# Start-up SiLU of the conditioning row, its copy in PSUM, and the adaLN row products that read the two

A Trainium2 kernel in raw Bass, reviewed for correctness before it was run.

## The reference

~~~python
import jax, jax.numpy as jnp
from jax import lax
import numpy as np
D_MODEL = 1024
BATCH = 1
SEQ = 256
DEPTH = 2
N_MIXERS = 2
CONV_WIDTH = 3
MLA_HEADS = 8
Q_LORA = 384
KV_LORA = 256
QK_NOPE = 128
QK_ROPE = 64
QK_HEAD = QK_NOPE + QK_ROPE
V_HEAD = 128
ROPE_THETA = 10000.0
ATTN_BLOCK = 128
PEER_HEADS = 8
PEER_KEYS = 128
PEER_EXPERTS = PEER_KEYS * PEER_KEYS
PEER_DKEY = 256
PEER_HALF = PEER_DKEY // 2
PEER_TOPK = 16
PEER_CHUNK = 128
NORM_EPS = 1e-6
kernel_name = "hybrid_shortconv_mla_peer_adaln"
def rms_norm(x, g):
    xf = x.astype(jnp.float32)
    y = xf * lax.rsqrt(jnp.mean(xf * xf, axis=-1, keepdims=True) + NORM_EPS)
    return (y * g.astype(jnp.float32)).astype(x.dtype)
def modulate(x, g, shift, scale):
    return rms_norm(x, g) * (1 + scale[:, None, :]) + shift[:, None, :]
def short_conv_mixer(h, w_in, w_conv, w_out):
    b_gate, c_gate, v = jnp.split(h @ w_in, 3, axis=-1)
    u = c_gate * v
    conv = lax.conv_general_dilated(
        u, w_conv[:, None, :].astype(u.dtype), window_strides=(1,),
        padding=[(CONV_WIDTH - 1, 0)], dimension_numbers=("NWC", "WIO", "NWC"),
        feature_group_count=D_MODEL)
    return (b_gate * conv) @ w_out
def apply_rope(x, cos, sin):
    half = x.shape[-1] // 2
    x1, x2 = x[..., :half], x[..., half:]
    return jnp.concatenate([x1 * cos - x2 * sin, x1 * sin + x2 * cos], axis=-1)
def mla_mixer(h, positions, w_in, q_a_g, kv_a_g, w_qb, w_kvb, q_g, k_g, w_out):
    B, S, _ = h.shape
    q_lat, kv_lat, k_rope = jnp.split(h @ w_in, [Q_LORA, Q_LORA + KV_LORA], axis=-1)
    q = (rms_norm(q_lat, q_a_g) @ w_qb).reshape(B, S, MLA_HEADS, QK_HEAD)
    kv = (rms_norm(kv_lat, kv_a_g) @ w_kvb).reshape(B, S, MLA_HEADS, QK_NOPE + V_HEAD)
    k_nope, v = kv[..., :QK_NOPE], kv[..., QK_NOPE:]
    k = jnp.concatenate(
        [k_nope, jnp.broadcast_to(k_rope[:, :, None, :], (B, S, MLA_HEADS, QK_ROPE))], axis=-1)
    q = rms_norm(q, q_g)
    k = rms_norm(k, k_g)
    inv_freq = ROPE_THETA ** (-jnp.arange(0, QK_ROPE, 2, dtype=jnp.float32) / QK_ROPE)
    ang = positions[..., None].astype(jnp.float32) * inv_freq
    cos = jnp.cos(ang)[:, :, None, :].astype(h.dtype)
    sin = jnp.sin(ang)[:, :, None, :].astype(h.dtype)
    q = jnp.concatenate([q[..., :QK_NOPE], apply_rope(q[..., QK_NOPE:], cos, sin)], axis=-1)
    k = jnp.concatenate([k[..., :QK_NOPE], apply_rope(k[..., QK_NOPE:], cos, sin)], axis=-1)
    scale = QK_HEAD ** -0.5
    outs = []
    for start in range(0, S, ATTN_BLOCK):
        end = start + ATTN_BLOCK
        s = jnp.einsum("bqhd,bkhd->bhqk", q[:, start:end], k[:, :end]).astype(jnp.float32) * scale
        mask = (start + jnp.arange(ATTN_BLOCK))[:, None] >= jnp.arange(end)[None, :]
        p = jax.nn.softmax(jnp.where(mask, s, -jnp.inf), axis=-1).astype(v.dtype)
        outs.append(jnp.einsum("bhqk,bkhd->bqhd", p, v[:, :end]))
    o = jnp.concatenate(outs, axis=1).reshape(B, S, MLA_HEADS * V_HEAD)
    return o @ w_out
def peer_mixer(h, w_q, subkeys, u_tab, v_tab):
    B, S, D = h.shape
    tokens = h.reshape(-1, PEER_CHUNK, D)
    def chunk_fn(xc):
        C = xc.shape[0]
        q = (xc @ w_q).reshape(C, PEER_HEADS, 2, PEER_HALF)
        s = jnp.einsum("chpd,hpnd->chpn", q, subkeys).astype(jnp.float32)
        top_s, top_i = lax.top_k(s, PEER_TOPK)
        cand = top_s[:, :, 0, :, None] + top_s[:, :, 1, None, :]
        best_s, best_pos = lax.top_k(cand.reshape(C, PEER_HEADS, PEER_TOPK * PEER_TOPK), PEER_TOPK)
        ia = jnp.take_along_axis(top_i[:, :, 0], best_pos // PEER_TOPK, axis=-1)
        ib = jnp.take_along_axis(top_i[:, :, 1], best_pos % PEER_TOPK, axis=-1)
        expert = ia * PEER_KEYS + ib
        g = jax.nn.softmax(best_s, axis=-1).astype(xc.dtype)
        act = jax.nn.gelu(jnp.einsum("chkd,cd->chk", u_tab[expert], xc), approximate=False) * g
        return jnp.einsum("chk,chkd->cd", act, v_tab[expert])
    return lax.map(chunk_fn, tokens).reshape(B, S, D)
def setup_inputs(seed: int = 0) -> dict:
    key = jax.random.key(seed)
    ks = jax.random.split(key, 24)
    f32 = jnp.float32
    n_conv = (DEPTH + N_MIXERS - 1) // N_MIXERS
    n_mla = DEPTH // N_MIXERS
    D = D_MODEL
    def nrm(k, shape, std):
        return jax.random.normal(k, shape, f32) * std
    def gain(k, shape):
        return 1.0 + 0.02 * jax.random.normal(k, shape, f32)
    x = jax.random.normal(ks[0], (BATCH, SEQ, D), f32)
    c = jax.random.normal(ks[1], (BATCH, D), f32)
    positions = jnp.broadcast_to(jnp.arange(SEQ, dtype=jnp.int32)[None, :], (BATCH, SEQ))
    return {
        "x": x,
        "c": c,
        "positions": positions,
        "tok_norm": gain(ks[2], (DEPTH, D)),
        "ch_norm": gain(ks[3], (DEPTH, D)),
        "ada_w": nrm(ks[4], (DEPTH, D, 6 * D), 0.5 * D ** -0.5),
        "ada_b": nrm(ks[5], (DEPTH, 6 * D), 0.02),
        "conv_in_w": nrm(ks[6], (n_conv, D, 3 * D), D ** -0.5),
        "conv_w": nrm(ks[7], (n_conv, CONV_WIDTH, D), CONV_WIDTH ** -0.5),
        "conv_out_w": nrm(ks[8], (n_conv, D, D), D ** -0.5),
        "mla_in_w": nrm(ks[9], (n_mla, D, Q_LORA + KV_LORA + QK_ROPE), D ** -0.5),
        "q_a_norm": gain(ks[10], (n_mla, Q_LORA)),
        "kv_a_norm": gain(ks[11], (n_mla, KV_LORA)),
        "q_b_w": nrm(ks[12], (n_mla, Q_LORA, MLA_HEADS * QK_HEAD), Q_LORA ** -0.5),
        "kv_b_w": nrm(ks[13], (n_mla, KV_LORA, MLA_HEADS * (QK_NOPE + V_HEAD)), KV_LORA ** -0.5),
        "q_norm": gain(ks[14], (n_mla, QK_HEAD)),
        "k_norm": gain(ks[15], (n_mla, QK_HEAD)),
        "mla_out_w": nrm(ks[16], (n_mla, MLA_HEADS * V_HEAD, D), (MLA_HEADS * V_HEAD) ** -0.5),
        "peer_q_w": nrm(ks[17], (DEPTH, D, PEER_HEADS * PEER_DKEY), D ** -0.5),
        "peer_subkeys": nrm(ks[18], (DEPTH, PEER_HEADS, 2, PEER_KEYS, PEER_HALF), PEER_HALF ** -0.5),
        "peer_u": nrm(ks[19], (DEPTH, PEER_EXPERTS, D), D ** -0.5),
        "peer_v": nrm(ks[20], (DEPTH, PEER_EXPERTS, D), 0.5),
    }
def reference(x, c, positions, tok_norm, ch_norm, ada_w, ada_b, conv_in_w, conv_w, conv_out_w,
              mla_in_w, q_a_norm, kv_a_norm, q_b_w, kv_b_w, q_norm, k_norm, mla_out_w,
              peer_q_w, peer_subkeys, peer_u, peer_v):
    c_act = jax.nn.silu(c)
    for i in range(DEPTH):
        mod = c_act @ ada_w[i] + ada_b[i]
        sh1, sc1, g1, sh2, sc2, g2 = jnp.split(mod, 6, axis=-1)
        h = modulate(x, tok_norm[i], sh1, sc1)
        j = i // N_MIXERS
        if i % N_MIXERS == 0:
            y = short_conv_mixer(h, conv_in_w[j], conv_w[j], conv_out_w[j])
        else:
            y = mla_mixer(h, positions, mla_in_w[j], q_a_norm[j], kv_a_norm[j], q_b_w[j],
                          kv_b_w[j], q_norm[j], k_norm[j], mla_out_w[j])
        x = x + g1[:, None, :] * y
        h = modulate(x, ch_norm[i], sh2, sc2)
        x = x + g2[:, None, :] * peer_mixer(h, peer_q_w[i], peer_subkeys[i], peer_u[i], peer_v[i])
    return x
_drawn_inputs = setup_inputs
def setup_inputs(seed=0):
    import zlib
    import numpy as np
    out = dict(_drawn_inputs(seed))
    spreads = {}
    factors = {'tok_norm': 3.017,
     'ch_norm': 19.67,
     'q_a_norm': 8.0,
     'kv_a_norm': 8.0,
     'q_norm': 8.0,
     'k_norm': 8.0}
    for name, (base, spread) in spreads.items():
        noise = np.random.default_rng([zlib.crc32(name.encode()), seed]).standard_normal(out[name].shape)
        drawn = base * np.exp(spread * noise) if base else spread * noise
        out[name] = __import__('jax').numpy.asarray(drawn.astype(out[name].dtype))
    for name, factor in factors.items():
        out[name] = (out[name] * factor).astype(out[name].dtype)
    return out
~~~

## The kernel before

This version failed with a data race:

~~~text
RaceCondition: Single-core race (core 0)
READ(bank5) without proper synchronization with prior op WRITE(bank5) which is Activation instruction #1, but this READ is only synchronized with Activation instructions through #0.
Prior Instruction I-6788 : ACT Activation wait:S[constants_landed]>=64 out=[dt.float32@bank5_set:[[1024, 128], [1, 1024]]] in=[dt.float32@crow_set:[[1024, 128], [1, 1024]], 0, 1, 0] func=ActivationFunctionType.Silu  update:S[silu_c_ready]++1
Current Instruction I-6791 : ACT TensorCopy out=[dt.float32@crow_set:[[1024, 128], [1, 1024]]] in=[dt.float32@bank5_set:[[1024, 128], [1, 1024]]] 
~~~

Parts that the change does not touch are left out, as marked.

~~~python
from contextlib import ExitStack
import numpy as np
import concourse.bass as bass
from concourse import mybir
F32 = mybir.dt.float32
F32R = mybir.dt.float32r
BF16 = mybir.dt.bfloat16
F16 = mybir.dt.float16
U32 = mybir.dt.uint32
I32 = mybir.dt.int32
ALU = mybir.AluOpType
ACT = mybir.ActivationFunctionType
AX = mybir.AxisListType
P = 128
D = 1024
KB = D // P
T = 256
TT = T // P
HEADS = 8
Q_LORA, KV_LORA, ROPE, NOPE, VH = 384, 256, 64, 128, 128
HALF_ROPE = ROPE // 2
QB, KVB = Q_LORA // P, KV_LORA // P
KEYS, TOPK = 128, 16
PAIRS = 2 * HEADS
SEL = HEADS * TOPK
EPS = 1e-6
QK_HEAD = NOPE + ROPE
RAW = 4
HI, LO = 4, 2
HI_LEAD = HI - 1
ADA = 4
ADA_FIRST = 40
QUART = KEYS // 4
AHEAD = QUART
GT = 16
DUP = 4
STEPS = ((0, 1), (2,), (3, 4), (5,))
QUAD = 4
CANDS = 64
CAND_ROWS = ((0, 0, 1, 16), (16, 1, 3, 8), (40, 4, 4, 4), (56, 8, 8, 1))
G_SCALE = 2.0 ** 14
NEG = -3.0e38
C_ID, C_ONE, C_MASK = 0, 128, 256
C_HEAD = 640
C_GROUP = C_HEAD + 15
C_FIRST = C_GROUP + 12
C_SPREAD = C_FIRST + 8
C_FREQ = C_SPREAD + 2 * P
C_N = C_FREQ + 1
V_TOK, V_CH, V_ADAB, V_CONV, V_QA, V_KVA, V_QN, V_KN = 0, 16, 32, 128, 152, 155, 157, 160
V_N = 164
STAGES = [("conv_in", 24), ("conv_out", 8), ("sel0", 24), ("ahead0", 24), ("mix0", 192), ("last0", 32),
# ... lines 53 to 63 left out
WIDTHS = {BASE["q_b"] + _j: 2 * Q_LORA for _j in range(6)} | {BASE["k_b"] + _j: 2 * KV_LORA for _j in range(4)}
TWO_PI = 2.0 * np.pi
# ... lines 66 to 68 left out
ROUND = 12582912.0
def program(nc, xT_in, c_in, pos_in, vec_in, con_in, ada_in, pan_in, key_in, iota_in, u_in, v_in, out):
    ctx = ExitStack()
    with ctx:
        def sb(name, shape, dt=F32):
            return ctx.enter_context(nc.sbuf_tensor(name, shape, dt))
        def sem(name):
            return ctx.enter_context(nc.semaphore(name))
# ... lines 77 to 79 left out
        eps = sb("eps", [P, 1])
        crow = sb("crow", [P, D])
        mod = sb("mod", [P, 96])
        ada_sum = sb("ada_sum", [P, 4])
# ... lines 84 to 116 left out
        posi = ring_g[:, 7808:8064].bitcast(I32)
        ada = arena[:, 10240:10240 + ADA * D].rearrange("p (a d) -> p a d", d=D)
        sq = arena[:, 0:2048]
        c_sb = arena[:, 2048:2048 + T]
# ... lines 121 to 158 left out
        banks = lambda b, n: ctx.enter_context(nc.psum_tensor(f"bank{b}", [P, n * 512], F32))
# ... lines 160 to 162 left out
        PAN = ps[0:2]
        STAT = ps[2]
        SC = ps[3:5]
        TR = ps[5:7]
        OV = ps[7]
        YB = ps[2:6]
        GB = ps[6:8]
        BC = [ps[b] for b in (0, 1, 3, 4, 5, 6)]
        silu_c = pair[:]
        u_pad = ps[7][:, 0:T + 2]
        conv_sum = ps[7][:, T + 2:T + 6]
# ... lines 174 to 191 left out
        ada_seen = sem("ada_slot_seen_free")
        s_silu = sem("silu_c_ready")
        x_ready = sem("x_ready")
        sq_ready = sem("squares_ready")
# ... lines 196 to 254 left out
        def ring(stage, j, unroll=0, it=0):
            i = BASE[stage] + j
            step = unroll // RAW * 16
            return i % RAW, i % LO, it * step + 16 * (i // RAW + 1), it * unroll + (i + 1)
        @block.sync
        def _(sp):
            def load(src, index, stage, j, unroll=0, it=0, width=D):
                slot, _, _, n = ring(stage, j, unroll, it)
                sp.wait_ge(lo_done, n)
                sp.dma_start(raw[:, slot, 0:width], src[bass.ds(index, 1), :, 0:width].rearrange("o p n -> p (o n)")
                             ).then_inc(landed[slot], 16)
            def load_panel(stage, j, unroll=0, it=0, width=D):
                load(pan_in, it * unroll + (DENSE[stage] + j), stage, j, unroll, it, width)
            def load_ada(n, row, slot):
                sp.wait_ge(ada_used, n + 1)
                sp.dma_start(ada[:, slot, :], ada_in[bass.ds(row, 1)].rearrange("o p n -> p (o n)")
                             ).then_inc(ada_landed[slot], 16)
            def load_experts(l):
                k0 = KEYS * l
# ... lines 274 to 290 left out
                with sp.Fori(0, 8) as it:
                    for j in range(4):
                        load(v_in, it * 4 + (k0 + 3 * QUART + j), f"last{l}", j, 4, it)
            sp.dma_start(crow[:], c_in.partition_broadcast(P)).then_inc(s_const, 16)
            sp.dma_start(vec[:], vec_in).then_inc(s_const, 16)
            sp.dma_start(xT[:], xT_in).then_inc(s_const, 16)
# ... lines 297 to 337 left out
        def _(pe):
# ... lines 339 to 365 left out
            def wait_split(stage, j, unroll, it):
                slot, lo_slot, _, n = ring(stage, j, unroll, it)
                pe.wait_ge(lo_done, n + RAW)
                return slot, lo_slot
            def u_panel(l, stage, j, unroll, it, nth, bank, halves=None):
                slots = wait_split(stage, j, unroll, it)
# ... lines 372 to 579 left out
        def _(act):
            def split_hi(stage, j, unroll=0, it=0):
                slot, _, count, n = ring(stage, j, unroll, it)
                width = D if unroll else WIDTHS.get(BASE[stage] + j, D)
                act.wait_ge(landed[slot], count)
                act.wait_ge(pan_done, n)
                nc.scalar.copy(w_hi[:, slot, 0:width], raw[:, slot, 0:width]).then_inc(hi_done, 1)
            def split_act(n, c0, width):
                act.wait_ge(f32_ready, n)
                nc.scalar.copy(act_hi[:, c0:c0 + width], lat[:, c0:c0 + width]).then_inc(act_hi_ready, 1)
            def warm(func):
                nc.scalar.activation(warm_to[:], eps[:], func)
# ... lines 592 to 595 left out
            def rms_of(n):
                act.wait_ge(sum_ready, n)
                nc.scalar.activation(rms[:, 0:T], STAT[:, 0:T], ACT.Sqrt, bias=eps[:], scale=1.0 / D
                                     ).then_inc(rms_ready, 1)
            def normalise(n, l, s0):
# ... lines 601 to 607 left out
            def residual_panels(stage):
                warm(ACT.Sqrt)
                for i in range(KB):
# ... lines 611 to 613 left out
                    if i + HI_LEAD < KB:
                        split_hi(stage, i + HI_LEAD)
            def gelu(l, stage, j, unroll, it, bank, slot):
                act.wait_ge(pan_done, ring(stage, j, unroll, it)[3] + HI)
                nc.scalar.activation(ring_g[:, bass.ds(slot * T, T)], bank[:, 0:T], ACT.Gelu).then_inc(pan_read[l], 1)
            def copy_gates(quarter, par, count, token0):
                act.wait_ge(g_done, count + 2)
                g = arena[:, quarter % 2 * QUART * T:(quarter % 2 + 1) * QUART * T].rearrange("p (a t) -> p a t", t=T)
                nc.scalar.copy(g[:, :, bass.ds(token0, GT)], GB[par][:].rearrange("p (t a) -> p a t", a=QUART)
                               ).then_inc(g_read, 1)
            def copy_first(quarter, count, token0):
                act.wait_ge(g_done, count + 2)
                g = arena[:, quarter % 2 * QUART * T:(quarter % 2 + 1) * QUART * T].rearrange("p (a t) -> p a t", t=T)
                for n in range(2):
                    i = nc.scalar.copy(g[:, :, bass.ds(token0 + n * (GT // 2), GT // 2)],
                                       GB[n][:].rearrange("p (t x a) -> p x a t", x=2, a=QUART)[:, 0])
                i.then_inc(g_first, 1)
            def split_weighted(par, count):
                act.wait_ge(w_mul, count)
                nc.scalar.copy(wt_hi[:, par, :], w32[:]).then_inc(wt_hi_ready, 1)
            def peer(l):
                rms_of(2 * l + 2)
# ... lines 636 to 641 left out
                with act.Fori(0, 2) as it:
                    for h in range(4):
                        for j in range(3):
                            i = 3 * h + j
                            split_hi(f"sel{l}", i + HI_LEAD, 12, it)
                            if j < 2:
                                act.wait_ge(pan_done, ring(f"sel{l}", i, 12, it)[3] + HI)
                                nc.scalar.copy(q_sb[:, j, :], PAN[i % 2][:, 0:T]).then_inc(pan_read[l], 1)
                            else:
                                gelu(l, f"sel{l}", i, 12, it, PAN[i % 2], it * 4 + h)
                def ahead_u(j, unroll=0, it=0):
                    split_hi(f"ahead{l}", j + HI_LEAD, unroll, it)
                    gelu(l, f"ahead{l}", j, unroll, it, PAN[j % 2], it * 4 + (HEADS + j))
                for j in range(6):
                    ahead_u(j)
                act.wait_ge(gate_in, l + 1)
                nc.scalar.activation(gate, gate, ACT.Exp).then_inc(gate_exp, 1)
                warm(ACT.Gelu)
                for j in range(6, 10):
                    ahead_u(j)
                for j in range(10, 12):
                    ahead_u(j)
                for t in range(TT):
                    act.wait_ge(idx_done, TT * l + t + 1)
                    i = nc.scalar.mul(g32_t[:, t * P:(t + 1) * P], GB[t][:, 2 * P:3 * P], G_SCALE)
                i.then_inc(gate_copied, 1)
                for t in range(TT):
                    for n, to in enumerate((ia_t, ib_t)):
                        i = nc.scalar.copy(to[:, t * P * DUP:(t + 1) * P * DUP].rearrange("p (t r) -> p t r", r=DUP),
                                           GB[t][:, n * P:(n + 1) * P].unsqueeze(2).broadcast_to([P, P, DUP]))
                i.then_inc(idx_copied, 1)
                for j in range(4):
                    ahead_u(12 + j)
                    copy_gates(0, j % 2, 64 * l + j + 1, j * GT)
                with act.Fori(0, 2) as it:
                    for j in range(4):
                        ahead_u(16 + j, 4, it)
                        for g in STEPS[j]:
                            copy_gates(0, g % 2, it * 6 + (64 * l + 4 + g + 1), (it * 6 + (4 + g)) * GT)
                split_weighted(0, 64 * l + 1)
                for q in range(3):
                    with act.Fori(0, 8) as it:
                        for s in range(2):
                            j = 64 * q + 4 * s
                            split_hi(f"mix{l}", j + HI_LEAD, 8, it)
                            gelu(l, f"mix{l}", j, 8, it, PAN[0], it * 4 + 2 * s)
                            split_hi(f"mix{l}", j + 1 + HI_LEAD, 8, it)
                            split_hi(f"mix{l}", j + 2 + HI_LEAD, 8, it)
                            gelu(l, f"mix{l}", j + 2, 8, it, PAN[1], it * 4 + (2 * s + 1))
                            copy_first(q + 1, it * 2 + (64 * l + 16 * (q + 1) + s + 1), (it * 2 + s) * GT)
                            split_weighted(1 - s, it * 2 + (64 * l + 16 * q + s + 2))
                            split_hi(f"mix{l}", j + 3 + HI_LEAD, 8, it)
                def last_body(it, end):
                    for s in range(2):
                        if not (end and s and l):
                            split_hi(f"last{l}", 2 * s + HI_LEAD, 4, it)
                        if not (end and s):
                            split_weighted(1 - s, it * 2 + (64 * l + 48 + s + 2))
                        if not (end and l):
                            split_hi(f"last{l}", 2 * s + 1 + HI_LEAD, 4, it)
                with act.Fori(0, 7) as it:
                    last_body(it, False)
                last_body(7, True)
                act.wait_ge(pan_done, ring(f"last{l}", 31)[3] + HI)
                for n in range(2):
                    i = nc.scalar.mul(yrow[:, n * 512:(n + 1) * 512], YB[n][:], 1.0 / G_SCALE)
                i.then_inc(y0_copied, 1)
                if l == 0:
                    warm(ACT.Sqrt)
                    for t in range(TT):
                        act.wait_ge(yt_added, 2 * t + 2)
                        squares(t)
            act.sem_inc(g_read, 2)
            act.wait_ge(s_const, 64)
            nc.scalar.activation(silu_c, crow[:], ACT.Silu).then_inc(s_silu, 1)
            for t in range(TT):
                squares(t)
            nc.scalar.copy(crow[:], silu_c)
            act.wait_ge(s_eps, 1)
            warm(ACT.Sqrt)
            rms_of(1)
            for j in range(2):
                split_hi("conv_in", j)
            normalise(1, 0, 0)
            split_hi("conv_in", 2)
            with act.Fori(0, 2) as it:
                for b in range(4):
                    for j in range(3):
                        split_hi("conv_in", 3 * b + j + HI_LEAD, 12, it)
            act.wait_ge(conv_gated, 1)
            for half in range(2):
                c = slice(half * D, (half + 1) * D)
                nc.scalar.copy(act_hi[:, c], act32[:, c]).then_inc(conv_hi, 1)
            residual_panels("conv_out")
            peer(0)
            rms_of(3)
            normalise(3, 1, 0)
            for j in range(7):
                split_hi("mla_in", j + HI_LEAD)
                if j == 3:
                    act.wait_ge(lat_in, 1)
                    nc.scalar.activation(sqn[:, 0:QB * T], lat[:, 0:QB * T], ACT.Square).then_inc(lat_sq, 1)
                if j == 5:
                    act.wait_ge(lat_sum, 1)
                    nc.scalar.activation(rms[:, 0:T], OV[:, 0:T], ACT.Sqrt, bias=eps[:], scale=1.0 / Q_LORA
                                         ).then_inc(lat_rms, 1)
                    act.wait_ge(lat_in, 2)
                    nc.scalar.activation(sqn[:, QB * T:5 * T], lat[:, QB * T:5 * T], ACT.Square).then_inc(lat_sq, 1)
            act.wait_ge(pan_done, ring("mla_in", 6)[3] + HI)
            split_act(1, 0, QB * T)
            act.wait_ge(lat_sum, 2)
            nc.scalar.activation(rms[:, T:2 * T], STAT[:, 0:T], ACT.Sqrt, bias=eps[:], scale=1.0 / KV_LORA
                                 ).then_inc(lat_rms, 1)
            split_act(2, QB * T, KVB * T)
            act.wait_ge(trig_in, 1)
            nc.scalar.activation(sinb, sinb, ACT.Sin)
            nc.scalar.activation(cosb, cosb, ACT.Sin).then_inc(trig, 1)
            warm(ACT.Sqrt)
            for j in range(6):
                split_hi("q_b", j + HI_LEAD)
            for j in range(4):
                split_hi("k_b", j + HI_LEAD)
                if j == 1:
                    act.wait_ge(evac["q_b"], 6 + 2)
                    nc.scalar.activation(sqn, qn, ACT.Square)
                    nc.scalar.activation(sqr, qr, ACT.Square).then_inc(head_sq, 1)
            split_hi("v_b", HI_LEAD)
            act.wait_ge(evac["k_b"], 4 + 2)
            nc.scalar.activation(sqk, kn, ACT.Square)
            nc.scalar.activation(sqkr, kraw, ACT.Square).then_inc(head_sq, 1)
            for i, bank in enumerate((OV, STAT)):
                act.wait_ge(head_sum, i + 1)
                nc.scalar.activation(rms[0:HEADS, i * T:(i + 1) * T], bank[0:HEADS, 0:T], ACT.Sqrt,
                                     bias=eps[0:HEADS], scale=1.0 / QK_HEAD).then_inc(head_rms, 1)
            warm(ACT.Exp)
            split_hi("v_b", 1 + HI_LEAD)
            act.wait_ge(q_rotated, 1)
            for h in range(HEADS):
                z = qz[:, 2 * h * T:(2 * h + 2) * T].rearrange("p (x t) -> p x t", t=T)
                src = rotq.rearrange("p (x i t) -> p x i t", x=2, t=T)[:, :, h // 4, :]
                c = C_GROUP + 4 + h % 4
                n = nc.scalar.activation(z, src, ACT.Copy, scale=con[:, c:c + 1])
            n.then_inc(qz_ready, 1)
            for i in range(HEADS + 3):
                if 2 <= i <= HEADS + 1:
                    act.wait_ge(p_tr, i - 1)
                    nc.scalar.copy(pT[:, i % 2, :], TR[i % 2][:, 0:384]).then_inc(p_copied, 1)
                if i < HEADS:
                    act.wait_ge(s_masked, i + 1)
                    for t, (c0, c1) in enumerate(((0, P), (P, 3 * P))):
                        e = nc.scalar.activation(s_sb[:, i % 3, c0:c1], s_sb[:, i % 3, c0:c1], ACT.Exp,
                                                 bias=smax[:, i % 3, t:t + 1], scale=float(QK_HEAD) ** -0.5,
                                                 accum_out=ssum[:, i % 3, t:t + 1])
                    e.then_inc(p_exp, 1)
                if i >= 3:
                    h = i - 3
                    act.wait_ge(o_done, h + 1)
                    nc.scalar.copy(act_hi[:, h * T:(h + 1) * T], (OV, STAT)[h % 2][:, 0:T]).then_inc(o_hi, 1)
            residual_panels("mla_out")
            peer(1)
        @block.gpsimd
        def _(pool):
            def split_lo(stage, j, unroll=0, it=0):
                slot, lo_slot, _, n = ring(stage, j, unroll, it)
                width = D if unroll else WIDTHS.get(BASE[stage] + j, D)
                pool.wait_ge(hi_done, n)
                pool.wait_ge(pan_done, n + HI - LO)
                pool.tensor_tensor(w_lo[:, lo_slot, 0:width], raw[:, slot, 0:width],
                                   w_hi[:, slot, 0:width].bitcast(F32), ALU.subtract).then_inc(lo_done, 1)
            def select_panels(l):
                with pool.Fori(0, 6) as it:
                    for j in range(4):
                        split_lo(f"sel{l}", j, 4, it)
                with pool.Fori(0, 6) as it:
                    for j in range(4):
                        split_lo(f"ahead{l}", j, 4, it)
                split_lo(f"mix{l}", 0)
            with pool.Fori(0, 2) as it:
                for j in range(12):
                    split_lo("conv_in", j, 12, it)
            with pool.Fori(0, 2) as it:
                for j in range(4):
                    split_lo("conv_out", j, 4, it)
            select_panels(0)
            with pool.Fori(0, 96 - ADA_FIRST) as it:
                pool.wait_ge(ada1_used, it + 1)
                pool.sem_inc(ada_seen, 1)
                pool.dma_start(ada1[:], ada_in[bass.ds(it + ADA_FIRST, 1)].rearrange("o p n -> p (o n)")
                               ).then_inc(ada1_landed, 16)
            pool.wait_ge(lo_done, ring("mla_in", 0)[3] + RAW)
            for j in range(1, 7):
                split_lo("mla_in", j)
            for stage, count in (("q_b", 6), ("k_b", 4), ("v_b", 2)):
                for j in range(count):
                    split_lo(stage, j)
            with pool.Fori(0, 2) as it:
                for j in range(4):
                    split_lo("mla_out", j, 4, it)
            select_panels(1)
        @block.vector
        def _(dve):
            def split_lo(stage, j, unroll=0, it=0):
                slot, lo_slot, _, n = ring(stage, j, unroll, it)
                width = D if unroll else WIDTHS.get(BASE[stage] + j, D)
                dve.wait_ge(hi_done, n)
                dve.wait_ge(pan_done, n + HI - LO)
                dve.tensor_tensor(w_lo[:, lo_slot, 0:width], raw[:, slot, 0:width], w_hi[:, slot, 0:width].bitcast(F32),
                                  ALU.subtract).then_inc(lo_done, 1)
            def split_act(n, c0, width):
                dve.wait_ge(act_hi_ready, n)
                dve.tensor_tensor(act_lo[:, c0:c0 + width], lat[:, c0:c0 + width],
                                  act_hi[:, c0:c0 + width].bitcast(F32), ALU.subtract).then_inc(act_ready, 1)
            def wait_product(stage, j, unroll=0, it=0):
                dve.wait_ge(pan_done, ring(stage, j, unroll, it)[3] + HI)
            def mod_col(l, s):
                return l * 48 + s * KB
            def modulation(col, n, sums=ada_sum):
                dve.drain()
                dve.tensor_tensor(mod[:, bass.ds(col, n)], sums[:, 0:n], vec[:, bass.ds(col + V_ADAB, n)], ALU.add)
                dve.drain()
            def ada_row(row, step, it, j):
                slot = row % ADA
                dve.wait_ge(ada_landed[slot], it * (step // ADA * 16) + 16 * (row // ADA + 1))
                dve.tensor_tensor_reduce(out=ada[:, slot, :], in0=ada[:, slot, :], in1=silu_c, scale=1.0,
                                         scalar=0.0, op0=ALU.mult, op1=ALU.add, accum_out=conv_sum[:, j:j + 1]
                                         ).then_inc(ada_used, 1)
            def ada1_row(n, j):
                dve.wait_ge(ada1_landed, n * 16 + 16)
                dve.tensor_tensor_reduce(out=ada1[:], in0=ada1[:], in1=crow[:], scale=1.0, scalar=0.0, op0=ALU.mult,
                                         op1=ALU.add, accum_out=ada_sum[:, j:j + 1]).then_inc(ada1_used, 1)
            def inverse_rms(n):
                dve.wait_ge(rms_ready, n)
                dve.reciprocal(rstd[:, 0:T], rms[:, 0:T])
            def scale_x(l, g0, s0, release=True):
                sc = mod_col(l, s0 + 1)
                dve.scalar_tensor_tensor(out=gain[:], in0=mod[:, sc:sc + KB], scalar=1.0, in1=vec[:, g0:g0 + KB],
                                         op0=ALU.add, op1=ALU.mult)
                dve.drain()
                for half in range(2):
                    for k in range(half * KB // 2, (half + 1) * KB // 2):
                        c = slice(k * T, (k + 1) * T)
                        dve.scalar_tensor_tensor(out=act32[:, c], in0=xT[:, c], scalar=gain[:, k:k + 1],
                                                 in1=rstd[:, 0:T], op0=ALU.mult, op1=ALU.mult)
                    dve.drain()
                    if release:
                        dve.sem_inc(scaled, 1)
            def normalised_lo(n, l, s0):
                sh = mod_col(l, s0)
                for half in range(2):
                    dve.wait_ge(norm_hi, 2 * n - 1 + half)
                    for k in range(half * KB // 2, (half + 1) * KB // 2):
                        c = slice(k * T, (k + 1) * T)
                        i = dve.scalar_tensor_tensor(out=act_lo[:, c], in0=act32[:, c], scalar=mod[:, sh + k:sh + k + 1],
                                                     in1=act_hi[:, c].bitcast(F32), op0=ALU.add, op1=ALU.subtract)
                    i.then_inc(norm_ready, 1)
            def add_to_x(stage, l, last_count):
                dve.drain()
                dve.sem_inc(evac[stage], 2)
                for j in range(KB):
                    if l == 0:
                        ada_row(32 + j, 0, 0, j % 4)
                    wait_product(stage, j)
                    xk = xT[:, j * T:(j + 1) * T]
                    dve.scalar_tensor_tensor(out=xk, in0=PAN[j % 2][:, 0:T], scalar=mod[:, mod_col(l, 2) + j:mod_col(l, 2) + j + 1],
                                             in1=xk, op0=ALU.mult, op1=ALU.add).then_inc(evac[stage], 1)
                    dve.drain()
                    dve.wait_ge(sq_block, 8 * l + j + 1)
                    sqk = sq[:, j * T:(j + 1) * T]
                    if j == 0:
                        dve.tensor_copy(sq_part, sqk)
                    else:
                        dve.tensor_tensor(sq_part if j < KB - 1 else sq_sum, sq_part, sqk, ALU.add)
                    if l == 0 and j % 4 == 3:
                        modulation(29 + j, 4, conv_sum)
                dve.drain()
                dve.sem_inc(sq_summed, 1)
                dve.sem_inc(x_ready, 1)
            def best_first(sets, release=0):
                for src, vals, _, _ in sets:
                    dve.max(vals[:, 0:8], src)
                dve.drain()
                for src, vals, idx, _ in sets:
                    dve.max_index(idx[:, 0:8], vals[:, 0:8], src)
                for i, (src, vals, _, spare) in enumerate(sets):
                    r = dve.match_replace(spare, vals[:, 0:8], src, NEG)
                    if i % TT == TT - 1 and i < release * TT:
                        r.then_inc(sc_used, 1)
                dve.drain()
# ... lines 930 to 1044 left out
            def add_gates(quarter, nth, token0):
# ... lines 1046 to 1051 left out
                i.then_inc(g_read, 1)
            def weigh(slot, key, count):
                dve.drain()
                dve.wait_ge(g_read, count)
                dve.tensor_tensor(w32[:], ring_g[:, bass.ds(slot * T, 2 * T)], arena[:, bass.ds(key * T, 2 * T)],
                                  ALU.mult).then_inc(w_mul, 1)
            def split_weighted(par, count):
# ... lines 1059 to 1216 left out
                        for x in range(2):
                            dst = (qr, kr)[x5][:, 2 * x * T:(2 * x + 2) * T]
                            src = two(dst) if i == 0 else kraw[:, x * T:(x + 1) * T].unsqueeze(1).broadcast_to([P, 2, T])
                            n = dve.scalar_tensor_tensor(out=two(dst), in0=src, scalar=vec[:, g + 1 + x:g + 2 + x],
                                                         in1=two(b[:]), op0=ALU.mult, op1=ALU.mult)
                    else:
                        p2 = (i - 2) % 4
                        hd = (qn, kn)[x5][:, 2 * p2 * T:2 * (p2 + 1) * T]
                        n = dve.scalar_tensor_tensor(out=hd, in0=hd, scalar=vec[:, g:g + 1], in1=b[:], op0=ALU.mult,
                                                     op1=ALU.mult)
                    n.then_inc(bc_used, 1)
                scaled_heads(0)
                dve.wait_ge(head_rms, 2)
                dve.reciprocal(rstd[0:HEADS, T:2 * T], rms[0:HEADS, T:2 * T]).then_inc(head_rstd, 1)
                dve.drain()
                dve.wait_ge(trig, 1)
                rotate(qr, rotq)
                dve.sem_inc(q_rotated, 1)
                for i in range(1, 5):
                    scaled_heads(i)
                dve.drain()
                rotate(kr, rot)
                for i in range(5, 10):
                    scaled_heads(i)
                dve.drain()
                dve.sem_inc(qk_ready, 1)
                for i in range(HEADS + 3):
                    if 1 <= i <= HEADS:
                        h = i - 1
                        dve.wait_ge(p_exp, h + 1)
                        dve.reciprocal(ssum[:, h % 3, :], ssum[:, h % 3, :])
                        dve.drain()
                        for t, (c0, c1) in enumerate(((0, P), (P, 3 * P))):
                            n = dve.tensor_scalar(s_sb[:, h % 3, c0:c1], s_sb[:, h % 3, c0:c1],
                                                  ssum[:, h % 3, t:t + 1], None, ALU.mult)
                        n.then_inc(p_norm, 1)
                    if i < HEADS:
                        h = i
                        dve.wait_ge(s_done, h + 1)
                        dve.tensor_tensor(s_sb[:, h % 3, :], SC[h % 2][:, 0:384], con[:, C_MASK:C_MASK + 384], ALU.add)
                        dve.drain()
                        for t, (c0, c1) in enumerate(((0, P), (P, 3 * P))):
                            dve.tensor_reduce(smax[:, h % 3, t:t + 1], s_sb[:, h % 3, c0:c1], AX.X, ALU.max)
                        dve.drain()
                        dve.tensor_scalar(smax[:, h % 3, :], smax[:, h % 3, :], -float(QK_HEAD) ** -0.5, None, ALU.mult
                                          ).then_inc(s_masked, 1)
                    if i >= 3:
                        h = i - 3
                        dve.wait_ge(o_hi, h + 1)
                        c = slice(h * T, (h + 1) * T)
                        dve.tensor_tensor(act_lo[:, c], (OV, STAT)[h % 2][:, 0:T], act_hi[:, c].bitcast(F32),
                                          ALU.subtract).then_inc(o_copied, 1)
                add_to_x("mla_out", 1, 3)
            dve.memset(eps[:], EPS)
            dve.memset(zero[:].bitcast(F32), 0.0)
            dve.memset(u_pad[:, 0:2], 0.0).then_inc(s_eps, 1)
            dve.sem_inc(lo_done, RAW)
            dve.sem_inc(ada_used, ADA)
            dve.sem_inc(ada1_used, 1)
            dve.sem_inc(sc_used, 2)
            dve.wait_ge(s_const, 64)
            dve.wait_ge(s_silu, 1)
            with dve.Fori(0, 2) as it:
                for j in range(4):
                    ada_row(j, 4, it, j)
                modulation(it * 4 + KB, 4, conv_sum)
            inverse_rms(1)
            scale_x(0, V_TOK, 0, release=False)
            with dve.Fori(0, 2) as it:
                for j in range(4):
                    ada_row(KB + j, 4, it, j)
                modulation(it * 4, 4, conv_sum)
            dve.sem_inc(scaled, 2)
            normalised_lo(1, 0, 0)
            dve.sem_inc(evac["conv_in"], 2)
            with dve.Fori(0, 2) as it:
                for b in range(4):
                    ada_row(16 + 2 * b, 8, it, 2 * (b % 2))
                    wait_product("conv_in", 3 * b, 12, it)
                    dve.tensor_copy(c_sb, PAN[3 * b % 2][:, 0:T]).then_inc(evac["conv_in"], 1)
                    ada_row(17 + 2 * b, 8, it, 2 * (b % 2) + 1)
                    if b % 2:
                        modulation(it * 8 + (16 + 4 * (b // 2)), 4, conv_sum)
                    dve.drain()
                    wait_product("conv_in", 3 * b + 1, 12, it)
                    dve.tensor_tensor(u_pad[:, 2:2 + T], PAN[(3 * b + 1) % 2][:, 0:T], c_sb, ALU.mult
                                      ).then_inc(evac["conv_in"], 1)
                    dve.drain()
                    tap = lambda i: vec[:, bass.ds(it * 4 + (V_CONV + i * KB + b), 1)]
                    dve.tensor_scalar(conv_t, u_pad[:, 0:T], tap(0), None, ALU.mult)
                    for i in (1, 2):
                        dve.drain()
                        dve.scalar_tensor_tensor(out=conv_t, in0=u_pad[:, i:i + T], scalar=tap(i), in1=conv_t,
                                                 op0=ALU.mult, op1=ALU.add)
                    dve.drain()
                    wait_product("conv_in", 3 * b + 2, 12, it)
                    k = bass.ds((it * 4 + b) * T, T)
                    dve.tensor_tensor(act32[:, k], PAN[(3 * b + 2) % 2][:, 0:T], conv_t, ALU.mult
                                      ).then_inc(evac["conv_in"], 1)
            dve.drain()
            dve.sem_inc(conv_gated, 1)
            for half in range(2):
                dve.wait_ge(conv_hi, half + 1)
                c = slice(half * D, (half + 1) * D)
                dve.tensor_tensor(act_lo[:, c], act32[:, c], act_hi[:, c].bitcast(F32), ALU.subtract
                                  ).then_inc(conv_split, 1)
            add_to_x("conv_out", 0, 1)
            peer(0)
            attention()
            peer(1)
def shape_constants():
    con = np.zeros((P, C_N), np.float32)
    con[:, C_ID:C_ID + P] = np.eye(P)
    con[:, C_ONE:C_ONE + P] = 1.0
    tri = np.where(np.arange(P)[:, None] >= np.arange(P)[None, :], 0.0, -1.0e30)
    con[:, C_MASK:C_MASK + P] = tri
    con[:, C_MASK + 2 * P:C_MASK + 3 * P] = tri
    con[:, C_HEAD + 7] = 1.0
    for j in range(4):
        con[32 * j:32 * j + 32, C_GROUP + 4 + j] = 1.0
    for h in range(HEADS):
        con[h, C_SPREAD + 32 * h:C_SPREAD + 32 * h + 32] = 1.0
    con[0:32, C_FIRST:C_FIRST + HEADS] = 1.0
    freq = np.float32(10000.0) ** (-np.arange(0, ROPE, 2, dtype=np.float32) / np.float32(ROPE))
    con[:, C_FREQ] = np.tile(freq.astype(np.float32), 4)
    return con
def kernel(x, c, positions, tok_norm, ch_norm, ada_w, ada_b, conv_in_w, conv_w, conv_out_w,
           mla_in_w, q_a_norm, kv_a_norm, q_b_w, kv_b_w, q_norm, k_norm, mla_out_w,
           peer_q_w, peer_subkeys, peer_u, peer_v):
    import concourse.bacc as bacc
    from concourse.bass_utils import run_bass_kernel_spmd
    def cols(v):
        return np.ascontiguousarray(v).reshape(-1, P).T
# ... lines 1350 to 1365 left out
    rope_in = [np.tile(mla_in_w[0][:, lora + h * HALF_ROPE:lora + (h + 1) * HALF_ROPE], (1, 4)) for h in range(2)]
# ... lines 1367 to 1375 left out
    ropes = lambda v: [np.tile(v[NOPE + h * HALF_ROPE:NOPE + (h + 1) * HALF_ROPE], 4)[:, None] for h in range(2)]
# ... lines 1377 to 1395 left out
    ins = [nc.dram_tensor("in_" + n, a.shape, mybir.dt.from_np(a.dtype), kind="ExternalInput").ap() for n, a in arrays.items()]
    out = nc.dram_tensor("out", (P, KB * T), F32, kind="ExternalOutput").ap()
# ... lines 1398 to 1401 left out
~~~

## The change

The SiLU of the conditioning vector is needed in two places: in SBUF (`crow`) for the later `ada1_row` products, and in PSUM (`silu_c`, banks 5 and 6) for the `ada_row` products up to the conv output. The scalar engine now computes it in place in `crow`, waits for its own completion through `s_silu`, and copies it to `silu_c`, raising `s_silu` to 2. The vector engine starts its first eight rows from `crow` at count 1. It moves to `silu_c` only after count 2.

~~~diff
--- before.py
+++ after.py
@@ -712,12 +712,13 @@
                         act.wait_ge(yt_added, 2 * t + 2)
                         squares(t)
             act.sem_inc(g_read, 2)
             act.wait_ge(s_const, 64)
-            nc.scalar.activation(silu_c, crow[:], ACT.Silu).then_inc(s_silu, 1)
+            nc.scalar.activation(crow[:], crow[:], ACT.Silu).then_inc(s_silu, 1)
+            act.wait_ge(s_silu, 1)
+            nc.scalar.copy(silu_c, crow[:]).then_inc(s_silu, 1)
             for t in range(TT):
                 squares(t)
-            nc.scalar.copy(crow[:], silu_c)
             act.wait_ge(s_eps, 1)
             warm(ACT.Sqrt)
             rms_of(1)
             for j in range(2):
@@ -858,12 +859,12 @@
             def modulation(col, n, sums=ada_sum):
                 dve.drain()
                 dve.tensor_tensor(mod[:, bass.ds(col, n)], sums[:, 0:n], vec[:, bass.ds(col + V_ADAB, n)], ALU.add)
                 dve.drain()
-            def ada_row(row, step, it, j):
+            def ada_row(row, step, it, j, by=silu_c):
                 slot = row % ADA
                 dve.wait_ge(ada_landed[slot], it * (step // ADA * 16) + 16 * (row // ADA + 1))
-                dve.tensor_tensor_reduce(out=ada[:, slot, :], in0=ada[:, slot, :], in1=silu_c, scale=1.0,
+                dve.tensor_tensor_reduce(out=ada[:, slot, :], in0=ada[:, slot, :], in1=by, scale=1.0,
                                          scalar=0.0, op0=ALU.mult, op1=ALU.add, accum_out=conv_sum[:, j:j + 1]
                                          ).then_inc(ada_used, 1)
             def ada1_row(n, j):
                 dve.wait_ge(ada1_landed, n * 16 + 16)
@@ -1277,12 +1278,13 @@
             dve.wait_ge(s_const, 64)
             dve.wait_ge(s_silu, 1)
             with dve.Fori(0, 2) as it:
                 for j in range(4):
-                    ada_row(j, 4, it, j)
+                    ada_row(j, 4, it, j, crow[:])
                 modulation(it * 4 + KB, 4, conv_sum)
             inverse_rms(1)
             scale_x(0, V_TOK, 0, release=False)
+            dve.wait_ge(s_silu, 2)
             with dve.Fori(0, 2) as it:
                 for j in range(4):
                     ada_row(KB + j, 4, it, j)
                 modulation(it * 4, 4, conv_sum)
~~~

## The check

The check is the build for the chip, then a run in the instruction-level simulator with its race detector on. The run must end, and the outputs must be finite and agree with the reference within bounds. The ways it can end:

A. it passes
B. a data race: two accesses to the same memory (SBUF, PSUM or DRAM) that nothing orders, a PSUM bank conflict among them
C. a semaphore race: a wait that different increments can meet, or an increment or clear that is not ordered with a wait and can change what the wait sees
D. deadlock or hang: instructions wait on each other for ever, whether the build finds the cycle, the simulator stops, or the run times out
E. NaN or inf turns up in an output or on the way
F. wrong values: finite, but they differ from the reference by more than the check allows
G. a read of memory that was never written or still holds another tile's data, or an access out of bounds
H. the build refuses the kernel: no space, an operand or instruction that the hardware rules do not allow, or a check of the builder such as low-precision accumulation
I. the chip stops the program with an error

## The review, before the run

**The reported race.** Previously ACT wrote `silu_c` and later read it with no wait. Now `activation(crow[:], crow[:], ACT.Silu).then_inc(s_silu, 1)` is followed by `act.wait_ge(s_silu, 1)`, and only then does `copy(silu_c, crow[:])` read `crow`. The increment sits on the producing instruction, so the wait orders the read after the write. The Trainium skill's VectorE page reports that a same-engine read-after-write, on ScalarE's accumulator output too, can go stale without such a wait. The old trailing `copy(crow[:], silu_c)` is gone, so ACT has no unsynchronised read of `silu_c` left.

**`crow`.** It is filled by DMA, and ACT waits for `s_const` 64 before the in-place SiLU. DVE waits for `s_const` 64 and `s_silu` 1 before its first read. After that, the ACT copy and DVE rows 0–7 both only read it. The later `ada1_row` reads are covered by the same DVE wait. In the old version the final write of `crow` signalled nothing to DVE, so that gap is closed as well.

**`silu_c`.** Its one visible writer is the ACT copy, which raises `s_silu` to 2. Its readers are the `ada_row` calls with the default operand: rows 8–15, 16–31 and 32–39. The first of these follows `dve.wait_ge(s_silu, 2)`. The default `by=silu_c` is bound to an access pattern that already exists. The first loop passes `crow[:]` on both trips.

**Counts on `s_silu`.** There are two increments, both from ACT, the second behind a wait on the first. Waits are 1 (ACT), 1 and 2 (DVE). None sits in a loop and nothing visible clears the semaphore. Count 1 can only mean that the SiLU has completed, so no other increment can satisfy it early.

**Deadlock.** ACT's new wait depends only on its own earlier instruction. DVE's wait for 2 comes after `inverse_rms(1)`, which needs `rms_ready` from an ACT instruction issued after the copy. It closes no cycle.

**Banks.** The ACT copy writes banks 5 and 6 while DVE rows 0–7 read SBUF and accumulate into `conv_sum` in bank 7. The skill's PSUM page makes bank and quadrant the unit of collision, and these are different banks. Visible conv-stage uses are PAN (banks 0, 1), STAT (2) and `u_pad`/`conv_sum` (7). TR, YB, GB and BC reuse banks 5 or 6 in later phases, behind `x_ready` and `sq_summed`, which follow row 39.

**`ada_row` counts.** Rows 0–7 wait for 16 and 32 per slot, rows 8–15 for 48 and 64, rows 16–31 for 80 to 128, rows 32–39 for 144 and 160. This gives ten loads per slot and 40 rows, matching `ADA_FIRST = 40`.

**`conv_sum`.** `modulation` drains before and after its read, so the next group of four accumulator writes is ordered. Columns T+2 to T+5 do not overlap `u_pad`.

**Operands.** In-place ACT on fp32 with identical patterns is ordinary. Each `ada_row` has at most one PSUM tensor input, which is VectorE's limit. The two SBUF operands of the first loop start at the same partition. The previous trace shows ACT already issuing a 1024-wide fp32 output at `bank5`, so that shape built.

**Numerics.** Both locations hold the same fp32 SiLU. Only the memory read by rows 0–7 differs. No element is read before it is written.

**Least trusted place.** The lifetime of `silu_c` in banks 5 and 6 up to row 39 deserves the least trust. The earlier run stopped near its start, so most of the kernel has not been exercised with this layout, and much of the PE code is not shown. A PE write to `ps[5]` or `ps[6]` during conv would surface as a race. The visible dependencies argue against it: the mixer's activations need the finished residual.

Chances: A 82%, B 8%, C 1%, D 2%, E 1%, F 3%, G 1%, H 1%, I 1%.

Forecast: A.

## The result

The version passed the check. It also gave the right result on a Trainium2 chip.

## Why

**The pair that failed.** The earlier run named an ACT write of `bank5` by the SiLU and a later ACT read of `bank5` by `nc.scalar.copy(crow[:], silu_c)`. The message said the read was synchronised only "through #0", while the write was Activation instruction #1. Two `squares(t)` calls stood between them in the code, and they did not order them. The SiLU did raise `s_silu`, but ACT did not wait on it.

**What orders it now.** The SiLU writes `crow` in place with `.then_inc(s_silu, 1)`. The next line is `act.wait_ge(s_silu, 1)`, and only then does `nc.scalar.copy(silu_c, crow[:])` read `crow`. Dropping that wait would leave an ACT write followed by an ACT read of the same bytes, the same shape as the pair reported before. That variant was not run. The Trainium skill's VectorE page measures stale reads of this kind between consecutive instructions of one engine.

**The two sources for DVE.** Count 1 covers `crow`, and rows 0 to 7 are passed `crow[:]` behind `dve.wait_ge(s_silu, 1)`. Count 2 covers `silu_c`, and rows 8 to 15 come after `dve.wait_ge(s_silu, 2)`. Had the first loop kept the default `by=silu_c`, it would have read PSUM behind a count that says nothing about the copy (not run). While rows 0 to 7 run, both ACT and DVE only read `crow`, so the overlap is harmless.

The wait for 2 may be covered twice. It stands after `inverse_rms(1)`, which waits for `rms_ready`, and `rms_of(1)` raises that later in ACT's code than the copy. No run shows whether the kernel would also pass without the explicit wait.

**Counts.** In the printed code `s_silu` rises twice, both times from ACT, and the second increment is behind a wait on the first. The visible waits are for 1, 1 and 2, all outside loops. As far as the printed code goes, a value of 1 therefore means that the SiLU is complete.

**Progress.** ACT's wait for 1 is met by its own preceding instruction. In ACT's code the copy comes before `rms_of(1)`. In DVE's code the wait for 2 comes after the wait inside `inverse_rms(1)`. DVE waits for ACT there, and nothing visible makes the copy wait for DVE.

**Banks.** `silu_c` is 1024 fp32 wide, two banks of 512, starting at bank 5. `conv_sum` lies in `ps[7]`, and the conv stage's panel products lie in `ps[0:2]`. The last visible use of `silu_c` is row 39, in the last pass of `add_to_x("conv_out", 0, 1)`. The drain and the increments of `sq_summed` and `x_ready` come after it.

**Rows.** The waits on each slot run 16, 32, then 48, 64, then 80 to 128, then 144, 160. That is ten loads in each of four slots, 40 rows, and `ADA_FIRST` is 40. The change leaves this arithmetic alone.

**What is not settled.** The passing run shows that no race was reported in the left-out PE code or in the later uses of banks 5 and 6. The printed lines do not show which waits keep them apart.

## On a chip

A simulator pass does not by itself settle what the silicon does with two engines on one PSUM bank, where the Trainium skill's PSUM page describes an error status and wrong data, which near the edge of an overlap can come even without the error. Here a run on a Trainium2 chip also gave the right result, so for that run the question is closed. No repeated runs or other inputs are shown.

## The review in hindsight

The forecast was right. The deciding step was: "the wait orders the read after the write", checked against the pair in the race report and followed by matching each `s_silu` count to the memory it covers. The row counts and the distance between banks 5 to 6 and bank 7 were also worked out with numbers.

One sentence says more than the code supports. Of the old copy into `crow` it states that it "signalled nothing to DVE, so that gap is closed as well". The copy carried no increment of its own, but `rms_of(1)` followed it on ACT and DVE waits for that `rms_ready` in `inverse_rms(1)`, ahead of every `ada1_row`. Whether there was a real gap was never shown, since the earlier run stopped at another pair.

By the same reasoning, the wait for count 2 may be a second cover rather than the only one. The review noted the order of the copy and `rms_of(1)` for deadlock, but did not draw this consequence.

## What to carry to other kernels

When one engine writes a buffer and reads it back, look for a wait that covers the write or an explicit drain between the two; other instructions in between did not order the pair in the failing run. When a result is kept in two places, give each place its own count and check that every reader waits for the count of the place it reads. After such a repair, follow the copy in PSUM to its last reader before trusting that its banks are free for reuse.
